# A change to a kernel

A Trainium2 kernel in Tile. Each change is traced through the code before it is run; then its result is given, and at the end why.

## The inputs

From the reference program:

~~~python
D_MODEL = 2048
BATCH = 1
SEQ = 256
DEPTH = 4
N_MIXERS = 3
EPS = 1e-6
A_GROUPS = ((128, 1), (512, 4), (2048, 16))
A_N_GROUPS = 3
A_HEADS_PER_GROUP = 8
A_HEAD_DIM = 128
A_WIDTH = A_HEADS_PER_GROUP * A_HEAD_DIM
A_QKV_COLS = 3 * A_N_GROUPS * A_WIDTH
A_IN_COLS = A_QKV_COLS + A_WIDTH
A_ROT_DIM = A_HEAD_DIM // 4
A_ROPE_THETA = 500000.0
A_BLOCK = 128
B_WIDTH = D_MODEL
B_CONV_WIDTH = 31
B_IN_COLS = 3 * B_WIDTH
C_QK_DIM = 256
C_HEADS = D_MODEL // C_QK_DIM
C_V_DIM = 2 * C_QK_DIM
C_QK_WIDTH = C_HEADS * C_QK_DIM
C_V_WIDTH = C_HEADS * C_V_DIM
C_IN_COLS = 2 * C_QK_WIDTH + 2 * C_V_WIDTH
C_CHUNK = 128
C_ROPE_THETA = 10000.0
N_A = (DEPTH + 2) // 3
N_B = (DEPTH + 1) // 3
N_C = DEPTH // 3
kernel_name = "hybrid_dilated_conv_retention_trunk"
_drawn_inputs = setup_inputs
def setup_inputs(seed: int = 0) -> dict:
    key = jax.random.key(seed)
    ks = jax.random.split(key, 16)
    f32 = jnp.float32
    def dense(k, shape, fan_in):
        return jax.random.normal(k, shape, f32) * (fan_in ** -0.5)
    x = jax.random.normal(ks[0], (BATCH, SEQ, D_MODEL), f32)
    offset = jax.random.randint(ks[1], (BATCH, 1), 0, 4096, dtype=jnp.int32)
    positions = (jnp.arange(SEQ, dtype=jnp.int32)[None, :] + offset).astype(jnp.int32)
    norm_w = 1.0 + 0.02 * jax.random.normal(ks[2], (DEPTH, D_MODEL), f32)
    final_norm_w = 1.0 + 0.02 * jax.random.normal(ks[3], (D_MODEL,), f32)
    a_w_in = dense(ks[4], (N_A, D_MODEL, A_IN_COLS), D_MODEL)
    a_w_out = dense(ks[5], (N_A, A_WIDTH, D_MODEL), A_WIDTH)
    b_w_in = dense(ks[6], (N_B, D_MODEL, B_IN_COLS), D_MODEL)
    b_conv_w = dense(ks[7], (N_B, B_CONV_WIDTH, B_WIDTH), B_CONV_WIDTH)
    b_conv_b = 0.01 * jax.random.normal(ks[8], (N_B, B_WIDTH), f32)
    b_ln_w = 1.0 + 0.02 * jax.random.normal(ks[9], (N_B, B_WIDTH), f32)
    b_ln_b = 0.01 * jax.random.normal(ks[10], (N_B, B_WIDTH), f32)
    b_w_out = dense(ks[11], (N_B, B_WIDTH, D_MODEL), B_WIDTH)
    c_w_in = dense(ks[12], (N_C, D_MODEL, C_IN_COLS), D_MODEL)
    c_w_out = dense(ks[13], (N_C, C_V_WIDTH, D_MODEL), C_V_WIDTH)
    return {"x": x, "positions": positions, "norm_w": norm_w, "final_norm_w": final_norm_w,
            "a_w_in": a_w_in, "a_w_out": a_w_out,
            "b_w_in": b_w_in, "b_conv_w": b_conv_w, "b_conv_b": b_conv_b,
            "b_ln_w": b_ln_w, "b_ln_b": b_ln_b, "b_w_out": b_w_out,
            "c_w_in": c_w_in, "c_w_out": c_w_out}
def setup_inputs(seed=0):
    import zlib
    import numpy as np
    out = dict(_drawn_inputs(seed))
    spreads = {}
    factors = {'final_norm_w': 2.944, 'b_conv_b': 5.45, 'b_ln_w': 5.218, 'b_ln_b': 8.0}
    for name, (base, spread) in spreads.items():
        noise = np.random.default_rng([zlib.crc32(name.encode()), seed]).standard_normal(out[name].shape)
        drawn = base * np.exp(spread * noise) if base else spread * noise
        out[name] = __import__('jax').numpy.asarray(drawn.astype(out[name].dtype))
    for name, factor in factors.items():
        out[name] = (out[name] * factor).astype(out[name].dtype)
    return out
~~~

## The kernel

This version passes the check below. Parts that the changes do not touch are left out, as marked.

~~~python
import math
from collections import deque
from contextlib import ExitStack
import numpy as np
import concourse.bass as bass
from concourse import mybir
from concourse._compat import with_exitstack
F32 = mybir.dt.float32
F32R = mybir.dt.float32r
I32 = mybir.dt.int32
AF = mybir.ActivationFunctionType
OP = mybir.AluOpType
PSUM = bass.MemoryType.PSUM
D = 2048
S = 256
KT = D // 128
EPS = 1e-6
NEG = -1e30
A_GCOLS = 3072
A_QKV = 9216
TAPS = 31
BUD = 4.7
BUD2 = 5.5
LOV = 46
PAD = TAPS - 1
NH_C = 8
TWO_PI = 2.0 * math.pi
PI_LO = 3.1415925
CW1 = 6.28125
CW2 = float(np.float32(math.floor((TWO_PI - CW1) * 2.0 ** 17) / 2.0 ** 17))
CW3 = float(np.float32(TWO_PI - CW1 - CW2))
MAGIC = 12582912.0
class Piece:
    def __init__(self, src, kk, n, mm, after=None, before=None, lo="v", budget=3.0):
        self.src, self.kk, self.n = src, kk, n
        self.mm, self.after, self.before, self.lo, self.budget = mm, after, before, lo, budget
        self.prep = None
@with_exitstack
def tile_hybrid_trunk(ctx: ExitStack, tc, x, positions, norm_w, final_norm_w, a_w_in, a_w_out,
                      b_w_in, b_conv_w, b_conv_b, b_ln_w, b_ln_b, b_w_out, c_w_in, c_w_out,
                      ident_d, mask_d, decay_d, freq_d, out):
    nc = tc.nc
    T, V, A, G = nc.tensor, nc.vector, nc.scalar, nc.gpsimd
    glob = ctx.enter_context(tc.tile_pool(name="glob", bufs=1))
    wpool = ctx.enter_context(tc.tile_pool(name="w", bufs=3))
    psum = ctx.enter_context(tc.tile_pool(name="psum", bufs=1, space=PSUM))
    ctx.enter_context(tc.manual_schedule())
    def ps_acc():
        return psum.tile([128, 512], F32, name="ps_acc", tag="acc", bufs=4)
    def ps_s():
        return psum.tile([128, 512], F32, name="ps_s", tag="s", bufs=2)
    def ps_t():
        return psum.tile([128, 512], F32, name="ps_t", tag="t", bufs=2)
    ident = glob.tile([128, 128], F32, name="ident")
    ones = glob.tile([128, 128], F32, name="ones")
    eps = glob.tile([128, 1], F32, name="eps")
    masks = glob.tile([128, 768], F32, name="masks")
    nw = glob.tile([128, KT, 4], F32, name="nw")
    bw = glob.tile([128, KT, 34], F32, name="bw")
    ropeA = glob.tile([32, 2, S], F32, name="ropeA")
    ropeC = glob.tile([128, 2, S], F32, name="ropeC")
    rstd = glob.tile([128, S], F32, name="rstd")
    rstd_p = glob.tile([128, S], F32, name="rstd_p")
    rcol = glob.tile([128, 2], F32, name="rcol")
    ssq = glob.tile([128, 2, S], F32, name="ssq")
    freq = glob.tile([128, 4], F32, name="freq")
    X = [glob.tile([128, 2, S], F32, name=f"x{i}") for i in range(8)]
    XHL = [glob.tile([128, 2, 2, S], F32R, name=f"xhl{i}") for i in range(8)]
    side, slow, rare = deque(), deque(), deque()
    scope = {}
    def open_scope(name, ntmp=5):
        def f():
            scope["ntmp"] = ntmp
            flush()
            if "stack" in scope:
                scope["stack"].close()
            st = ExitStack()
            scope["stack"] = st
            scope["pool"] = st.enter_context(tc.tile_pool(name=name, bufs=1, reuse_waits="tile"))
        return f
    def lt(shape, dt, tag, bufs=1):
        return scope["pool"].tile(shape, dt, name=tag, tag=tag, bufs=bufs)
    def tmp(shape):
        return lt(shape, F32, "tmp", scope["ntmp"])
    def push(cost, fn, brk=False, front=False):
        (side.appendleft if front else side.append)((cost, fn, brk))
    def pop(budget, avail):
        done = False
        while side and avail > 0 and (side[0][0] <= budget or not done):
            c, fn, brk = side.popleft()
            fn()
            done = True
            budget -= c
            avail -= 1
            if brk:
                break
    def flush():
        while side or slow or rare:
            for q in (slow, rare):
                if q:
                    q.popleft()()
            if side:
                side.popleft()[1]()
    def mm_ws(np_, p, kts, hold, xs, nb=1):
        def f(wh, wl):
            if p == 0:
                hold["ps"] = [ps_acc() for _ in range(nb)]
            last = p == np_ - 1
            kk = len(kts)
            order = [(nt, i) for nt in range(2 * nb) for i in range(kk)]
            if hold.get("kouter") and p == 0:
                order = [(nt, i) for i in range(kk) for nt in range(2 * nb)]
            for nt, i in order:
                xh, xl = xs(kts[i])
                ps = hold["ps"][nt // 2][:, (nt % 2) * S:(nt % 2 + 1) * S]
                w_h = wh[:, i, nt * 128:(nt + 1) * 128]
                w_l = wl[:, i, nt * 128:(nt + 1) * 128]
                st = p == 0 and nt % 2 == 0 and i == 0
                T.matmul(ps, w_h, xh, start=st, stop=False, skip_group_check=True)
                T.matmul(ps, w_h, xl, start=False, stop=False, skip_group_check=True)
                T.matmul(ps, w_l, xh, start=False, stop=last and i == kk - 1, skip_group_check=True)
        return f
    def mm_xs2(np_, p, kts, hold, xs):
        def f(wh, wl):
            if p == 0:
                hold["ps"] = [ps_acc()]
            kk = len(kts)
            for t in range(2):
                for i in range(kk):
                    ps = hold["ps"][0][:, t * 256:(t + 1) * 256]
                    xh, xl = (v[:, t * 128:(t + 1) * 128] for v in xs(kts[i]))
                    T.matmul(ps, xh, wh[:, i, :], start=p == 0 and t == 0 and i == 0, stop=False,
                             skip_group_check=True)
                    T.matmul(ps, xh, wl[:, i, :], start=False, stop=False, skip_group_check=True)
                    T.matmul(ps, xl, wh[:, i, :], start=False, stop=p == np_ - 1 and i == kk - 1,
                             skip_group_check=True)
        return f
    def mm_xs(np_, p, kts, hold, xs):
        def f(wh, wl):
            if p == 0:
                hold["ps"] = [ps_acc(), ps_acc()]
            kk = len(kts)
            order = [(i, t) for i in range(kk) for t in range(2)]
            if p == np_ - 1:
                order = [(i, t) for t in range(2) for i in range(kk)]
            for i, t in order:
                ps = hold["ps"][t]
                xh, xl = (v[:, t * 128:(t + 1) * 128] for v in xs(kts[i]))
                T.matmul(ps, xh, wh[:, i, :], start=p == 0 and i == 0, stop=False)
                T.matmul(ps, xh, wl[:, i, :], start=False, stop=False)
                T.matmul(ps, xl, wh[:, i, :], start=False, stop=p == np_ - 1 and i == kk - 1)
        return f
    def x_of(kt):
        return XHL[kt // 2][:, kt % 2, 0], XHL[kt // 2][:, kt % 2, 1]
    pieces = []
    def wslab(w, kt0, kk, c0, n):
        return w[kt0 * 128:(kt0 + kk) * 128, c0:c0 + n].rearrange("(k p) n -> p k n", p=128)
    def chunk_ws(w, c0, nk, after, xs=x_of, kt0=0, before=None, lo=lambda p: "v", budget=3.0, hold=None,
                 mm=None):
        hold = {} if hold is None else hold
        mm = mm or mm_ws
        np_ = nk // 8
        for p in range(np_):
            kts = list(range(p * 8, p * 8 + 8))
            pieces.append(Piece(wslab(w, kt0 + p * 8, 8, c0, 256), 8, 256, mm(np_, p, kts, hold, xs),
                                after=(lambda: after(hold["ps"][0])) if p == np_ - 1 else None,
                                before=before if p == 0 else None, lo=lo(p), budget=budget))
    def group_ws(w, c0, nk, after, xs, before=None, budget=3.0, lo=lambda p: "v"):
        holds = [{}, {}]
        np_ = nk // 4
        for p in range(np_):
            kts = list(range(p * 4, p * 4 + 4))
            for e in range(2):
                def done(e=e):
                    for b in range(2):
                        after(c0 // 256 + 2 * e + b, holds[e]["ps"][b])
                pieces.append(Piece(wslab(w, p * 4, 4, c0 + e * 512, 512), 4, 512,
                                    mm_ws(np_, p, kts, holds[e], xs, nb=2),
                                    after=done if p == np_ - 1 else None,
                                    before=before if p == 0 and e == 0 else None, lo=lo(p), budget=budget))
    def defer_first(n0, s1, s2, last=1):
        pieces[n0 + last].prep = s1
        def f(after=pieces[n0 + last].after):
            s2()
            after()
        pieces[n0 + last].after = None
        pieces[n0 + last + 1].prep = f
    def chunk_xs(w, c0, nk, after, xs=x_of, before=None, budget=3.0):
        hold = {}
        np_ = nk // 4
        for p in range(np_):
            kts = list(range(p * 4, p * 4 + 4))
            pieces.append(Piece(wslab(w, p * 4, 4, c0, 512), 4, 512, mm_xs(np_, p, kts, hold, xs),
                                after=(lambda: after(hold["ps"])) if p == np_ - 1 else None,
                                before=before if p == 0 else None, budget=budget))
    def row2(r):
        return r[:, None, :].to_broadcast([128, 2, S])
    def v3(ap):
        return ap.rearrange("p (n t) -> p n t", n=2)
    def norm_stats(perm_in, want_perm, want_col):
        def s1():
            ps = ps_t()
            for j in range(2):
                T.matmul(ps[:, 0:S], ones, ssq[:, j], start=j == 0, stop=j == 1)
            dst = rstd_p if perm_in else rstd
            A.activation(dst, ps[:, 0:S], AF.Sqrt, bias=eps)
            V.reciprocal(dst, dst)
            if want_perm and not perm_in:
                V.tensor_copy(rstd_p.rearrange("p (a b m) -> p a b m", a=4, b=4),
                              rstd.rearrange("p (m b a) -> p a b m", b=4, a=4))
        def s2():
            src = rstd_p if want_perm else rstd
            ps = ps_t()
            for t in range(2):
                T.transpose(ps[:, t * 128:(t + 1) * 128], src[:, t * 128:(t + 1) * 128], ident)
            V.tensor_copy(rcol, ps[:, 0:S].rearrange("p (t q) -> p t q", t=2)[:, :, 0])
        return s1, (s2 if want_col else None)
    def accum_ssq(c, sq):
        if c == 0:
            G.tensor_copy(ssq, sq)
        else:
            G.tensor_tensor(ssq, ssq, sq, op=OP.add)
    late = {}
    def new_x(c, ps, layer, perm):
        V.tensor_tensor(X[c], v3(ps), X[c], op=OP.add)
        if layer is None:
            return
        w = [nw[:, 2 * c + j, layer:layer + 1] for j in range(2)]
        hold = {}
        def hi():
            if perm:
                xw = hold["xw"] = tmp([128, 2, S])
                for j in range(2):
                    A.activation(xw[:, j].rearrange("p (a b m) -> p a b m", a=4, b=4),
                                 X[c][:, j].rearrange("p (m b a) -> p a b m", b=4, a=4), AF.Copy, scale=w[j])
                A.activation(XHL[c][:, :, 0], xw, AF.Copy)
            else:
                for j in range(2):
                    A.activation(XHL[c][:, j, 0], X[c][:, j], AF.Copy, scale=w[j])
            hold["sq"] = tmp([128, 2, S])
            A.activation(hold["sq"], X[c], AF.Square)
        def lo():
            if perm:
                V.tensor_tensor(XHL[c][:, :, 1], hold["xw"], XHL[c][:, :, 0].bitcast(F32), op=OP.subtract)
            else:
                for j in range(2):
                    V.scalar_tensor_tensor(XHL[c][:, j, 1], X[c][:, j], w[j], XHL[c][:, j, 0].bitcast(F32),
                                           op0=OP.mult, op1=OP.subtract)
            accum_ssq(c, hold["sq"])
        def both(prev):
            if prev:
                prev()
            hi()
        prev = late.pop("lo", None)
        if c < 7:
            late["lo"] = lo
            slow.append(lambda: both(prev))
        else:
            while slow:
                slow.popleft()()
            both(prev)
            lo()
    def rope_tables(dst, P, pos, f, sgn):
        a = tmp([128, S])[:P]
        n = tmp([128, S])[:P]
        V.tensor_scalar(a, pos, f, None, op0=OP.mult)
        V.tensor_scalar(n, a, 1.0 / TWO_PI, MAGIC, op0=OP.mult, op1=OP.add)
        V.tensor_scalar(n, n, MAGIC, None, op0=OP.subtract)
        for c in (CW1, CW2, CW3):
            V.scalar_tensor_tensor(a, n, -c, a, op0=OP.mult, op1=OP.add)
        V.tensor_scalar(a, a, PI_LO, -PI_LO, op0=OP.min, op1=OP.max)
        A.activation(n, a, AF.Sin, scale=0.5)
        A.activation(dst[:, 1], a, AF.Sin)
        V.tensor_tensor(n, n, n, op=OP.mult)
# ... lines 275 to 277 left out
    def load_pos(perm):
        pi = lt([128, S], I32, "tmp", scope["ntmp"])
        A.dma_start(pi, bass.AP(tensor=positions.tensor, offset=positions.offset, ap=[[0, 128], [1, S]]))
        pf = tmp([128, S])
        if perm:
            V.tensor_copy(pf.rearrange("p (a b m) -> p a b m", a=4, b=4),
                          pi.rearrange("p (m b a) -> p a b m", b=4, a=4))
        else:
            V.tensor_copy(pf, pi)
        return pf
    tc_open = []
    def layer_a(L, wi, wo, first, next_layer, final):
        st = {}
        VT, QK, ZT, OT = {}, {}, {}, {}
        def enter():
            open_scope("start" if first else f"a{L}", 7)()
            if first:
                start()
        def start():
# ... lines 297 to 302 left out
            for c4 in range(4):
                for t in range(2):
                    for a in range(2):
                        src = bass.AP(tensor=x.tensor, offset=x.offset + (2 * t + a) * D + c4 * 512,
                                      ap=[[4 * D, 4], [16 * D, 16], [1, 512]])
                        nc.sync.dma_start(xin[c4][a * 64:(a + 1) * 64, t, :], src)
                if c4 < 3:
                    load(c4)
# ... lines 311 to 316 left out
            B_ = {}
            def prep(c4):
# ... lines 319 to 325 left out
                for c in (2 * c4, 2 * c4 + 1):
# ... lines 327 to 330 left out
                    for j in range(2):
                        w = nw[:, 2 * c + j, L:L + 1]
                        V.scalar_tensor_tensor(XHL[c][:, j, 1], p3[:, j], w, XHL[c][:, j, 0].bitcast(F32),
                                               op0=OP.mult, op1=OP.subtract)
            def keep(c4):
                for c in (2 * c4, 2 * c4 + 1):
                    p3 = v3(B_[c])
                    sq = tmp([128, 2, S])
                    A.activation(sq, B_[c], AF.Square)
                    accum_ssq(c, sq)
                    for j in range(2):
                        V.tensor_copy(X[c][:, j].rearrange("p (m b a) -> p a b m", b=4, a=4),
                                      p3[:, j].rearrange("p (a b m) -> p a b m", a=4, b=4))
# ... lines 344 to 365 left out
        def params():
            pos, par = {}, []
            for h in range(2):
# ... lines 369 to 374 left out
                par.append(t)
            def turn(h):
                ps = ps_t()
                for i in range(8):
                    T.transpose(ps[:, i * 34:(i + 1) * 34], par[h][:, i * 128:(i + 1) * 128], ident[:34, :34])
                V.tensor_copy(bw[:, h * 8:(h + 1) * 8], ps[:, 0:272].rearrange("p (k c) -> p k c", c=34))
# ... lines 381 to 387 left out
        def after_v(g, half):
            def f(ps):
                v = lt([128, 2, 512], F32, "v", 7)
                VT[g, half] = v
                A.activation(v[:, 0], ps[0], AF.Copy, scale=rcol[:, 0:1])
                V.tensor_scalar(v[:, 1], ps[1], rcol[:, 1:2], None, op0=OP.mult)
            return f
        def after_qk(g, w, hp):
            def f(ps):
                q = lt([128, 2, S], F32, "qk", 8)
                QK[g, w, hp] = q
                V.tensor_tensor(q, v3(ps), row2(rstd_p), op=OP.mult)
                sw = tmp([128, 2, S])[:32]
                V.stream_shuffle(sw, q[:32], [(i + 16) % 32 for i in range(32)])
                G.tensor_tensor(q[:32], q[:32], ropeA[:, 0:1].to_broadcast([32, 2, S]), op=OP.mult)
                G.tensor_tensor(sw, sw, ropeA[:, 1:2].to_broadcast([32, 2, S]), op=OP.mult)
                G.tensor_tensor(q[:32], q[:32], sw, op=OP.add)
            return f
        def attention(hp):
            units = [(h, qt) for h in range(2) for qt in range(2)]
            U = {}
            scale = 128.0 ** -0.5
            def scores(u):
# ... lines 411 to 428 left out
                U[u] = p
            def turn(u):
                p = U[u]
                ps = ps_t()
                for b in range(4):
                    T.transpose(ps[:, b * 128:(b + 1) * 128], p[:, b * 128:(b + 1) * 128], ident)
                pt = tmp([128, 512])
                A.activation(pt, ps, AF.Copy)
                U[u] = pt
            def values(u):
# ... lines 439 to 447 left out
                blocks = [(0, 0, g0), (0, 1, g0 + 128), (1, qt, g1), (2, qt, g1 + 128)]
                for n, (g, kt, b) in enumerate(blocks):
                    T.matmul(ps, VT[g, hd // 4][:, kt, cs], pt[:, b:b + 128], start=n == 0, stop=n == 3)
                A.activation(o[:, h, qt * 128:(qt + 1) * 128], ps, AF.Copy)
            for n in range(7):
                def group(n=n):
                    if n >= 3:
                        values(units[n - 3])
                    if 2 <= n < 6:
                        turn(units[n - 2])
                    if n < 4:
                        scores(units[n])
                push(2.9, group, brk=True)
        def after_gate(hp):
            def f(ps):
                g = lt([128, 2, S], F32, "g", 3)
                V.tensor_tensor(g, v3(ps), row2(rstd_p), op=OP.mult)
                def z():
                    A.activation(g, g, AF.Silu)
                    zf = tmp([128, 2, S])
                    for h in range(2):
                        V.tensor_tensor(zf[:, h].rearrange("p (m b a) -> p a b m", b=4, a=4),
                                        OT[hp, "o"][:, h].rearrange("p (a b m) -> p a b m", a=4, b=4),
                                        g[:, h].rearrange("p (a b m) -> p a b m", a=4, b=4), op=OP.mult)
                    z_ = lt([128, 2, 2, S], F32R, "v", 7)
                    ZT[hp] = z_
                    A.activation(z_[:, :, 0], zf, AF.Copy)
                    V.tensor_tensor(z_[:, :, 1], zf, z_[:, :, 0].bitcast(F32), op=OP.subtract)
                push(1.5, z, front=hp < 3)
            return f
        s1, s2 = norm_stats(first, True, True)
        n0 = len(pieces)
        for i, (half, g) in enumerate((h, g) for h in range(2) for g in range(3)):
            chunk_xs(wi, g * A_GCOLS + 2048 + half * 512, KT, after_v(g, half), before=enter if i == 0 else None)
        defer_first(n0, s1, s2, 3)
        def qk(hp):
            for g in range(3):
                for w in range(2):
                    af = after_qk(g, w, hp)
                    if g == 2 and w == 1:
                        def af(ps, af=af):
                            af(ps)
                            attention(hp)
                    chunk_ws(wi, g * A_GCOLS + w * 1024 + hp * 256, KT, af)
        def gate(hp):
            chunk_ws(wi, A_QKV + hp * 256, KT, after_gate(hp), budget=4.6)
        for hp in range(4):
            qk(hp)
        for hp in range(4):
            gate(hp)
        def z_of(kt):
            return ZT[kt // 2][:, kt % 2, 0], ZT[kt // 2][:, kt % 2, 1]
        if not final:
            for c in range(8):
                chunk_ws(wo, c * 256, 8, lambda ps, c=c: new_x(c, ps, next_layer, False), xs=z_of,
                         before=flush if c == 0 else None, hold={"kouter": c == 0})
            return
        fin = {}
        def turn_x(c):
            def f():
                ps = ps_t()
                for j in range(2):
                    for t in range(2):
                        T.transpose(ps[:, (j * 2 + t) * 128:(j * 2 + t + 1) * 128],
                                    X[c][:, j, t * 128:(t + 1) * 128], ident)
                A.activation(X[c], ps, AF.Copy)
            return f
        def prep():
            for c in range(8):
                push(1.5, turn_x(c))
        pieces[n0].prep = prep
        def evict(c, t, ps):
            y = fin["y", c, t] = lt([128, 512], F32, "qk", 8)
            for e in range(2):
                V.tensor_tensor(y[:, e * 256:(e + 1) * 256].rearrange("p (j f) -> p j f", j=2),
                                ps[:, e * 256:(e + 1) * 256].rearrange("p (j f) -> p j f", j=2),
                                X[2 * c + e][:, :, t * 128:(t + 1) * 128], op=OP.add)
            A.activation(tmp([128, 512]), y, AF.Square, accum_out=fin["s"][:, t, c:c + 1])
            if c < 3:
                G.tensor_tensor(y, y, fin["fw", c // 2][:, c % 2], op=OP.mult)
        def finish(t):
            r = lt([128, 2], F32, "yr", 2)
            V.tensor_reduce(r[:, 0:1], fin["s"][:, t], mybir.AxisListType.X, OP.add)
            A.activation(r[:, 1:2], r[:, 0:1], AF.Sqrt, bias=eps, scale=1.0 / D)
            V.reciprocal(r[:, 1:2], r[:, 1:2])
            for c in (0, 2, 1, 3):
# ... lines 534 to 536 left out
                elif c == 0:
                    A.activation(y, y, AF.Copy, scale=r[:, 1:2])
                else:
                    V.tensor_scalar(y, y, r[:, 1:2], None, op0=OP.mult)
                nc.sync.dma_start(out[0, t * 128:(t + 1) * 128, c * 512:(c + 1) * 512], y)
        def after_out(c):
            def f(ps):
                for t in range(2):
                    evict(c, t, ps[t])
                    if c == 3:
                        finish(t)
            return f
        def enter_out():
            flush()
            fin["s"] = lt([128, 2, 4], F32, "ys")
            A.activation(lt([128, 1], F32, "warm"), eps, AF.Sqrt)
            for e in range(2):
                fw = fin["fw", e] = lt([128, 2, 512], F32, "v", 7)
                nc.sync.dma_start(fw, bass.AP(tensor=final_norm_w.tensor, offset=final_norm_w.offset + e * 1024,
                                              ap=[[0, 128], [1, 1024]]))
        for c in range(4):
            chunk_xs(wo, c * 512, 8, after_out(c), xs=z_of, before=enter_out if c == 0 else None)
    def layer_b(L, wi, wo, next_layer):
        CT, GT, ZT = {}, {}, {}
        ln = {}
        HEAD = 4
        def tok(ps, t):
            return ps[:, t * 256:(t + 1) * 256]
        def turn(src, dst):
            ps = ps_acc()
            for j in range(2):
                for t in range(2):
                    T.transpose(ps[:, j * S + t * 128:j * S + (t + 1) * 128], src[:, t, j * 128:(j + 1) * 128], ident)
            A.activation(dst, v3(ps), AF.Copy)
        def after_glu(c):
            def f(ps):
                sg = lt([128, 2, 256], F32, "sg", 2)
                for t in range(2):
                    A.activation(sg[:, t], tok(ps, t), AF.Sigmoid, scale=rcol[:, t:t + 1])
                ln["sg", c] = sg
            return f
        def after_val(c):
            def f(ps):
                sg = ln.pop(("sg", c))
                def m_():
                    for t in range(2):
                        V.scalar_tensor_tensor(sg[:, t], tok(ps, t), rcol[:, t:t + 1], sg[:, t],
                                               op0=OP.mult, op1=OP.mult)
                def t_():
                    u = lt([128, 2, PAD + S], F32, "u", 4)
                    G.memset(u[:, :, 0:PAD], 0.0)
                    turn(sg, u[:, :, PAD:])
                    conv(c, u)
                if c == 0:
                    m_()
                else:
                    slow.append(m_)
                slow.append(t_)
            return f
        def conv(c, u):
            ct = lt([128, 2, S], F32, "big", 19)
            CT[c] = ct
            st = {}
            def taps(k):
                def f():
                    if k == 0:
                        st["ps"] = [(ps_t if c % 2 else ps_s)() for _ in range(2)]
                    acc = [b[:, 0:S] for b in st["ps"]]
                    for j in range(2):
                        w = bw[:, 2 * c + j, k:k + 1]
                        src = u[:, j, k:k + S]
                        if k == 0:
                            A.activation(acc[j], src, AF.Identity, bias=bw[:, 2 * c + j, 31:32], scale=w)
                        else:
                            V.scalar_tensor_tensor(ct[:, j] if k == TAPS - 1 else acc[j], src, w, acc[j],
                                                   op0=OP.mult, op1=OP.add)
                return f
            for k in range(TAPS):
                push(0.78 if k else 0.1, taps(k))
                if k == 16 and c > 0:
                    push(0.0, lambda: rare.append(lambda: moments(c - 1)))
            if c == 7:
                layernorm()
        def add_to(key, src):
            if key in ln:
                G.tensor_tensor(ln[key], ln[key], src, op=OP.add)
            else:
                ln[key] = lt([128, 2, S], F32, key)
                G.tensor_copy(ln[key], src)
        D = {}
        def sq1(c, eng=None):
            D[c] = tmp([128, 2, S])
            (eng or G).tensor_tensor(D[c], CT[c], row2(ln["shift"]), op=OP.subtract)
        def sq2(c):
            A.activation(D[c], D[c], AF.Square)
        def sq3(c):
            add_to("lsq", D.pop(c))
        def moments(c):
            add_to("lsum", CT[c])
            if c == HEAD - 1:
                def mean():
                    ps = ln["ps"] = ps_acc()
                    for j in range(2):
                        T.matmul(ps[:, 0:S], ones, ln["lsum"][:, j], start=j == 0, stop=j == 1)
                def keep():
                    ln["shift"] = lt([128, S], F32, "shift")
                    A.activation(ln["shift"], ln["ps"][:, 0:S], AF.Copy, scale=8.0 / HEAD)
                rare.append(mean)
                rare.append(keep)
                for k in range(HEAD + 2):
                    def stage(k=k):
                        if k >= 2:
                            sq3(k - 2)
                        if 1 <= k <= HEAD:
                            sq2(k - 1)
                        if k < HEAD:
                            sq1(k)
                    rare.append(stage)
            elif c >= HEAD:
                for fn in (sq1, sq2, sq3):
                    rare.append(lambda fn=fn: fn(c))
        def layernorm():
            def st1():
                while rare:
                    rare.popleft()()
                sq1(7, V)
                sq2(7)
            def st2():
                for key, last in (("lsum", CT[7]), ("lsq", D[7])):
                    ps = ln["p" + key] = ps_acc()
                    for n, src in enumerate((ln[key][:, 0], ln[key][:, 1], last[:, 0], last[:, 1])):
                        T.matmul(ps[:, 0:S], ones, src, start=n == 0, stop=n == 3)
            def st3():
                mu = ln["mu"] = lt([128, S], F32, "mu")
                A.activation(mu, ln["plsum"][:, 0:S], AF.Copy)
                d = tmp([128, S])
                V.tensor_tensor(d, mu, ln["shift"], op=OP.subtract)
                V.tensor_tensor(d, d, d, op=OP.mult)
                r = ln["r"] = lt([128, S], F32, "lr")
                V.tensor_tensor(r, ln["plsq"][:, 0:S], d, op=OP.subtract)
                V.tensor_scalar(r, r, 0.0, None, op0=OP.max)
                A.activation(r, r, AF.Sqrt, bias=eps)
                V.reciprocal(r, r)
            push(1.0, st1, brk=True)
            push(1.0, st2, brk=True)
            push(2.0, st3, brk=True)
            def n1(c):
                (V if c < 2 else G).tensor_tensor(CT[c], CT[c], row2(ln["mu"]), op=OP.subtract)
                V.tensor_tensor(CT[c], CT[c], row2(ln["r"]), op=OP.mult)
            def n2(c):
                for j in range(2):
                    kt = 2 * c + j
                    A.activation(CT[c][:, j], CT[c][:, j], AF.Silu, bias=bw[:, kt, 33:34],
                                 scale=bw[:, kt, 32:33])
            def n3(c):
                V.tensor_tensor(CT[c], CT[c], GT[c], op=OP.mult)
                zh, zl = (lt([128, 2, S], F32R, "big", 19) for _ in range(2))
                ZT[c] = (zh, zl)
                A.activation(zh, CT[c], AF.Copy)
            def n4(c):
                zh, zl = ZT[c]
                V.tensor_tensor(zl, CT[c], zh.bitcast(F32), op=OP.subtract)
            def group(n):
                def f():
                    if n >= 2:
                        n4(n - 2)
                    if 1 <= n < 9:
                        n3(n - 1)
                    if n < 8:
                        n1(n)
                        n2(n)
                    if n >= 2:
                        ln["z"] = n - 2
                return f
            for n in range(10):
                push(2.0, group(n))
        def after_gate(c):
            def f(ps):
                sg = lt([128, 2, 256], F32, "sg", 2)
                for t in range(2):
                    A.activation(sg[:, t], tok(ps, t), AF.Silu, scale=rcol[:, t:t + 1])
                def t_():
                    GT[c] = lt([128, 2, S], F32, "big", 19)
                    turn(sg, GT[c])
                slow.append(t_)
            return f
        s1, s2 = norm_stats(False, False, True)
        n0 = len(pieces)
        def lo(p):
            return "g" if 6 <= len(pieces) - n0 < LOV else "v"
        for c in range(8):
            chunk_ws(wi, 2048 + c * 256, KT, after_glu(c), before=open_scope(f"b{L}") if c == 0 else None,
                     lo=lo, budget=BUD, mm=mm_xs2)
            chunk_ws(wi, c * 256, KT, after_val(c), lo=lo, budget=BUD, mm=mm_xs2)
        defer_first(n0, s1, s2)
        for c in range(8):
            chunk_ws(wi, 4096 + c * 256, KT, after_gate(c), lo=lo, budget=BUD2, mm=mm_xs2)
        def z_of(kt):
            return ZT[kt // 2][0][:, kt % 2], ZT[kt // 2][1][:, kt % 2]
        def ready():
            while slow:
                slow.popleft()()
            while ln.get("z", -1) < 1:
                side.popleft()[1]()
        for g in range(2):
            group_ws(wo, g * 1024, KT, lambda c, ps: new_x(c, ps, next_layer, False), z_of,
                     before=ready if g == 0 else None, budget=5.0)
    def layer_c(L, wi, wo, next_layer):
        st, ZT = {}, {}
        def enter():
            open_scope(f"c{L}")()
            st["rope"] = lt([128, 2, S], F32, "rope")
        def fold():
            for i in range(2):
                V.tensor_tensor(st["rope"][:, i], ropeC[:, i], rstd, op=OP.mult)
        def after_qk(h, w):
            def f(ps):
                o = lt([128, 2, S], F32, "qk", 3)
                st[w, h] = o
                m1 = tmp([128, 2, S])
                m2 = tmp([128, 2, S])
                V.tensor_tensor(m1, v3(ps), st["rope"][:, 0:1].to_broadcast([128, 2, S]), op=OP.mult)
                V.tensor_tensor(m2, v3(ps), st["rope"][:, 1:2].to_broadcast([128, 2, S]), op=OP.mult)
                V.tensor_tensor(o[:, 0], m1[:, 0], m2[:, 1], op=OP.subtract)
                V.tensor_tensor(o[:, 1], m1[:, 1], m2[:, 0], op=OP.add)
                if w == 0:
                    dc = lt([128, 384], F32, "dec", 2)
                    A.dma_start(dc, decay_d[h])
                    st["d", h] = dc
            return f
        def split(x, shape, tag):
            hi, lo = lt(shape, F32R, tag + "h"), lt(shape, F32R, tag + "l")
            A.activation(hi, x, AF.Copy)
            V.tensor_tensor(lo, x, hi.bitcast(F32), op=OP.subtract)
            return hi, lo
        def after_v(h):
            def f(ps):
                v = lt([128, 2, 512], F32, "v")
                m = lt([128, 4], F32, "vm", 2)
                for t in range(2):
                    A.activation(v[:, t], ps[t], AF.Copy, scale=rcol[:, t:t + 1], accum_out=m[:, t:t + 1])
                V.tensor_scalar(m[:, 2:4], m[:, 0:2], 1.0 / 512, None, op0=OP.mult)
                for t in range(2):
                    V.tensor_scalar(v[:, t], v[:, t], m[:, 2 + t:3 + t], None, op0=OP.subtract)
                st["v", h] = v
                retention(h)
            return f
        def after_gate(h):
            def f(ps):
                g = st["g", h] = lt([128, 2, 512], F32, "g")
                for t in range(2):
                    A.activation(g[:, t], ps[t], AF.Silu, scale=rcol[:, t:t + 1])
                if h == 7:
                    gated(h)
            return f
        def retention(h):
            def r0():
                st["vs", h] = split(st.pop(("v", h)), [128, 2, 512], "v")
            def r1():
                q, k = st.pop((0, h)), st.pop((1, h))
                ps = ps_s()
                for d in range(2):
                    T.matmul(ps[:, 0:256], k[:, d, 0:128], q[:, d, :], start=d == 0, stop=d == 1,
                             skip_group_check=True)
                for d in range(2):
                    T.matmul(ps[:, 256:384], k[:, d, 128:256], q[:, d, 128:256], start=False, stop=d == 1,
                             skip_group_check=True)
                s_ = lt([128, 384], F32, "s")
                V.tensor_tensor(s_, ps[:, 0:384], st.pop(("d", h)), op=OP.mult)
                st["s", h] = split(s_, [128, 384], "s")
            def r2():
                (vh, vl), (sh, sl) = st.pop(("vs", h)), st.pop(("s", h))
                o = st["o", h] = [ps_t(), ps_t()]
                for t in range(2):
                    for j in range(t + 1):
                        c = j * 256 + (t - j) * 128
                        for n, (a, b) in enumerate(((sh, vh), (sh, vl), (sl, vh))):
                            T.matmul(o[t], a[:, c:c + 128], b[:, j], start=j == 0 and n == 0,
                                     stop=j == t and n == 2)
                r = st["r", h] = lt([128, 4], F32, "ro", 2)
                for t in range(2):
                    A.activation(tmp([128, 512]), o[t], AF.Square, accum_out=r[:, t:t + 1])
                A.activation(r[:, 2:4], r[:, 0:2], AF.Sqrt, bias=eps, scale=1.0 / 512)
                V.reciprocal(r[:, 2:4], r[:, 2:4])
            push(1.3, r0)
            push(2.5, r1, brk=True)
            push(2.9, r2, brk=True)
            if h < 7:
                gated(h)
        def gated(h):
            def r3():
                g, o, r = st["g", h], st.pop(("o", h)), st.pop(("r", h))
                for t in range(2):
                    V.scalar_tensor_tensor(g[:, t], o[t], r[:, 2 + t:3 + t], g[:, t], op0=OP.mult, op1=OP.mult)
            def r4():
                g = st.pop(("g", h))
                for half in range(2):
                    ps = ps_s()
                    for j in range(2):
                        for t in range(2):
                            c = half * 256 + j * 128
                            T.transpose(ps[:, j * S + t * 128:j * S + (t + 1) * 128], g[:, t, c:c + 128], ident)
                    z_ = ZT[2 * h + half] = lt([128, 2, 2, S], F32R, "z", 6)
                    A.activation(z_[:, :, 0], v3(ps), AF.Copy)
                    V.tensor_tensor(z_[:, :, 1], v3(ps), z_[:, :, 0].bitcast(F32), op=OP.subtract)
            push(2.5, r3, brk=True)
            push(2.5, r4, brk=True)
        s1, s2 = norm_stats(False, False, True)
        def head(h, before):
            chunk_ws(wi, h * 256, KT, after_qk(h, 0), before=before)
            chunk_ws(wi, 2048 + h * 256, KT, after_qk(h, 1))
            parts = [lambda: chunk_xs(wi, 8192 + h * 512, KT, after_gate(h)),
                     lambda: chunk_xs(wi, 4096 + h * 512, KT, after_v(h))]
            for f in parts if h < 7 else parts[::-1]:
                f()
        def outp(p):
            def z_of(kt):
                z = ZT[4 * p + kt // 2]
                return z[:, kt % 2, 0], z[:, kt % 2, 1]
            need = 4 * p + 3
            for c in range(8):
                nl = next_layer if p == 3 else None
                chunk_ws(wo, c * 256, 8, lambda ps, c=c, nl=nl: new_x(c, ps, nl, True), xs=z_of, kt0=8 * p,
                         before=(lambda: ensure(need)) if c == 0 else None, hold={"kouter": c == 0 and p == 3})
        def ensure(i):
            while i not in ZT:
                side.popleft()[1]()
# ... lines 864 to 874 left out
    N = len(pieces)
    raw, split = {}, {}
    def load(i):
        if i < N:
            p = pieces[i]
            raw[i] = wpool.tile([128, p.kk, p.n], F32, name="raw", tag="raw", bufs=3)
            nc.sync.dma_start(raw[i], p.src)
    def cut(i, parts=1):
        if i < N:
            p = pieces[i]
            wh = wpool.tile([128, p.kk, p.n], F32R, name="wh", tag="wh", bufs=3)
            wl = wpool.tile([128, p.kk, p.n], F32R, name="wl", tag="wl", bufs=3)
# ... lines 887 to 894 left out
    for i in range(N):
# ... lines 896 to 905 left out
        if p.prep:
            p.prep()
        avail, waiting = len(side), (len(slow), len(rare))
        if p.after:
            p.after()
        pop(p.budget, avail)
        for q, n in zip((slow, rare), waiting):
            if n and q:
                q.popleft()()
    flush()
    scope["stack"].close()
_INS = ["x", "positions", "norm_w", "final_norm_w", "a_w_in", "a_w_out", "b_w_in", "b_conv_w", "b_conv_b",
# ... lines 918 to 921 left out
    tok = (idx % 16) * 16 + ((idx // 16) % 4) * 4 + idx // 64
    dist = tok[:, None] - tok[None, :]
    def band(window, dil):
        return (dist >= 0) & (dist <= window) & (dist % dil == 0)
# ... lines 926 to 938 left out
    def inv(rot, theta):
        e = -np.arange(0, rot, 2, dtype=np.float32) / np.float32(rot)
        return np.power(theta, e.astype(np.float64)).astype(np.float32)
# ... lines 942 to 948 left out
def kernel(**inputs):
# ... lines 950 to 954 left out
    for name, a in [(n, inputs[n]) for n in _INS] + list(_constants().items()):
        a = np.ascontiguousarray(a)
        arrays[f"in_{name}_dram"] = a
        args.append(nc.dram_tensor(f"in_{name}_dram", a.shape, mybir.dt.from_np(a.dtype), kind="ExternalInput").ap())
    args.append(nc.dram_tensor("out_0_dram", (1, S, D), F32, kind="ExternalOutput").ap())
# ... lines 960 to 964 left out
~~~

## The check

Each version is built for the chip and then run in the instruction-level simulator with its race detector on. The run must end, and the outputs must be finite and agree with the reference within bounds. A version can fail by a data race, a semaphore race, a deadlock, NaN or inf, wrong values, a read of memory that it has not written, or a refusal by the build. The simulator fills memory that was never written with NaN and refuses most reads of bytes that still belong to an earlier tile. Tile gives a tile its slot at its first write; tiles of one tag take their slots in the order in which the code first writes them, while other ready work may be reordered; a deadlock over slots is found when the kernel is built. The race detector takes semaphore waits and drains, with what follows from them, as order. Queue order serves between TensorE's matmuls and transposes, except in the row-tile case below; on another engine it does not order a compute instruction's write after an earlier compute instruction's read, whatever the distance. It also counts as data races, when nothing orders them, two engines on one PSUM bank and 32-partition quadrant, reads included; two matmuls from different row tiles of one tiling mode into one bank and quadrant; and two Pool instructions in which different Q7 cores both read or both write the same 16 partitions, the cores being counted from each operand's start partition. A wait on an engine's compute instruction covers its earlier compute instructions. Most reads of SBUF or PSUM bytes last written under another tensor's name are refused, padding included.

## Change 1, to the kernel above

~~~diff
--- before.py
+++ after.py
@@ -22,6 +22,7 @@
 BUD = 4.7
 BUD2 = 5.5
 LOV = 46
+NARROW = 4
 PAD = TAPS - 1
 NH_C = 8
 TWO_PI = 2.0 * math.pi
@@ -185,14 +186,14 @@
             after()
         pieces[n0 + last].after = None
         pieces[n0 + last + 1].prep = f
-    def chunk_xs(w, c0, nk, after, xs=x_of, before=None, budget=3.0):
+    def chunk_xs(w, c0, nk, after, xs=x_of, before=None, lo=lambda p: "v", budget=3.0):
         hold = {}
         np_ = nk // 4
         for p in range(np_):
             kts = list(range(p * 4, p * 4 + 4))
             pieces.append(Piece(wslab(w, p * 4, 4, c0, 512), 4, 512, mm_xs(np_, p, kts, hold, xs),
                                 after=(lambda: after(hold["ps"])) if p == np_ - 1 else None,
-                                before=before if p == 0 else None, budget=budget))
+                                before=before if p == 0 else None, lo=lo(p), budget=budget))
     def row2(r):
         return r[:, None, :].to_broadcast([128, 2, S])
     def v3(ap):
@@ -561,40 +562,41 @@
         ln = {}
         HEAD = 4
         def tok(ps, t):
-            return ps[:, t * 256:(t + 1) * 256]
+            return ps[t] if isinstance(ps, list) else ps[:, t * 256:(t + 1) * 256]
         def turn(src, dst):
             ps = ps_acc()
             for j in range(2):
                 for t in range(2):
                     T.transpose(ps[:, j * S + t * 128:j * S + (t + 1) * 128], src[:, t, j * 128:(j + 1) * 128], ident)
             A.activation(dst, v3(ps), AF.Copy)
-        def after_glu(c):
+        def after_glu(c, n):
             def f(ps):
-                sg = lt([128, 2, 256], F32, "sg", 2)
+                sg = lt([128, 2, 512], F32, "sg", 2)[:, :, :256 * n]
                 for t in range(2):
                     A.activation(sg[:, t], tok(ps, t), AF.Sigmoid, scale=rcol[:, t:t + 1])
                 ln["sg", c] = sg
             return f
-        def after_val(c):
+        def after_val(c, n):
             def f(ps):
                 sg = ln.pop(("sg", c))
                 def m_():
                     for t in range(2):
                         V.scalar_tensor_tensor(sg[:, t], tok(ps, t), rcol[:, t:t + 1], sg[:, t],
                                                op0=OP.mult, op1=OP.mult)
-                def t_():
-                    u = lt([128, 2, PAD + S], F32, "u", 4)
+                def t_(e):
+                    u = lt([128, 2, PAD + S], F32, "u", 5)
                     G.memset(u[:, :, 0:PAD], 0.0)
-                    turn(sg, u[:, :, PAD:])
-                    conv(c, u)
+                    turn(sg[:, :, e * 256:(e + 1) * 256], u[:, :, PAD:])
+                    conv(c + e, u)
                 if c == 0:
                     m_()
                 else:
                     slow.append(m_)
-                slow.append(t_)
+                for e in range(n):
+                    slow.append(lambda e=e: t_(e))
             return f
         def conv(c, u):
-            ct = lt([128, 2, S], F32, "big", 19)
+            ct = lt([128, 2, S], F32, "big", 18)
             CT[c] = ct
             st = {}
             def taps(k):
@@ -635,14 +637,12 @@
             add_to("lsum", CT[c])
             if c == HEAD - 1:
                 def mean():
-                    ps = ln["ps"] = ps_acc()
+                    ps = ps_acc()
                     for j in range(2):
                         T.matmul(ps[:, 0:S], ones, ln["lsum"][:, j], start=j == 0, stop=j == 1)
-                def keep():
                     ln["shift"] = lt([128, S], F32, "shift")
-                    A.activation(ln["shift"], ln["ps"][:, 0:S], AF.Copy, scale=8.0 / HEAD)
+                    A.activation(ln["shift"], ps[:, 0:S], AF.Copy, scale=8.0 / HEAD)
                 rare.append(mean)
-                rare.append(keep)
                 for k in range(HEAD + 2):
                     def stage(k=k):
                         if k >= 2:
@@ -662,18 +662,19 @@
                 sq1(7, V)
                 sq2(7)
             def st2():
-                for key, last in (("lsum", CT[7]), ("lsq", D[7])):
-                    ps = ln["p" + key] = ps_acc()
+                ps = v3(ps_acc())
+                for i, (key, last) in enumerate((("lsum", CT[7]), ("lsq", D[7]))):
+                    ln["p" + key] = ps[:, i]
                     for n, src in enumerate((ln[key][:, 0], ln[key][:, 1], last[:, 0], last[:, 1])):
-                        T.matmul(ps[:, 0:S], ones, src, start=n == 0, stop=n == 3)
+                        T.matmul(ps[:, i], ones, src, start=n + i == 0, stop=n == 3, skip_group_check=True)
             def st3():
                 mu = ln["mu"] = lt([128, S], F32, "mu")
-                A.activation(mu, ln["plsum"][:, 0:S], AF.Copy)
+                A.activation(mu, ln["plsum"], AF.Copy)
                 d = tmp([128, S])
                 V.tensor_tensor(d, mu, ln["shift"], op=OP.subtract)
                 V.tensor_tensor(d, d, d, op=OP.mult)
                 r = ln["r"] = lt([128, S], F32, "lr")
-                V.tensor_tensor(r, ln["plsq"][:, 0:S], d, op=OP.subtract)
+                V.tensor_tensor(r, ln["plsq"], d, op=OP.subtract)
                 V.tensor_scalar(r, r, 0.0, None, op0=OP.max)
                 A.activation(r, r, AF.Sqrt, bias=eps)
                 V.reciprocal(r, r)
@@ -690,7 +691,7 @@
                                  scale=bw[:, kt, 32:33])
             def n3(c):
                 V.tensor_tensor(CT[c], CT[c], GT[c], op=OP.mult)
-                zh, zl = (lt([128, 2, S], F32R, "big", 19) for _ in range(2))
+                zh, zl = (lt([128, 2, S], F32R, "big", 18) for _ in range(2))
                 ZT[c] = (zh, zl)
                 A.activation(zh, CT[c], AF.Copy)
             def n4(c):
@@ -712,25 +713,29 @@
                 push(2.0, group(n))
         def after_gate(c):
             def f(ps):
-                sg = lt([128, 2, 256], F32, "sg", 2)
-                for t in range(2):
-                    A.activation(sg[:, t], tok(ps, t), AF.Silu, scale=rcol[:, t:t + 1])
-                def t_():
-                    GT[c] = lt([128, 2, S], F32, "big", 19)
-                    turn(sg, GT[c])
-                slow.append(t_)
+                sg = lt([128, 2, 512], F32, "sg", 2)
+                for t in range(2):
+                    A.activation(sg[:, t], ps[t], AF.Silu, scale=rcol[:, t:t + 1])
+                def t_(e):
+                    GT[c + e] = lt([128, 2, S], F32, "big", 18)
+                    turn(sg[:, :, e * 256:(e + 1) * 256], GT[c + e])
+                for e in range(2):
+                    slow.append(lambda e=e: t_(e))
             return f
         s1, s2 = norm_stats(False, False, True)
         n0 = len(pieces)
         def lo(p):
             return "g" if 6 <= len(pieces) - n0 < LOV else "v"
-        for c in range(8):
-            chunk_ws(wi, 2048 + c * 256, KT, after_glu(c), before=open_scope(f"b{L}") if c == 0 else None,
+        for c in range(NARROW):
+            chunk_ws(wi, 2048 + c * 256, KT, after_glu(c, 1), before=open_scope(f"b{L}") if c == 0 else None,
                      lo=lo, budget=BUD, mm=mm_xs2)
-            chunk_ws(wi, c * 256, KT, after_val(c), lo=lo, budget=BUD, mm=mm_xs2)
+            chunk_ws(wi, c * 256, KT, after_val(c, 1), lo=lo, budget=BUD, mm=mm_xs2)
         defer_first(n0, s1, s2)
-        for c in range(8):
-            chunk_ws(wi, 4096 + c * 256, KT, after_gate(c), lo=lo, budget=BUD2, mm=mm_xs2)
+        for c in range(NARROW, 8, 2):
+            chunk_xs(wi, 2048 + c * 256, KT, after_glu(c, 2), lo=lo, budget=BUD)
+            chunk_xs(wi, c * 256, KT, after_val(c, 2), lo=lo, budget=BUD)
+        for c in range(0, 8, 2):
+            chunk_xs(wi, 4096 + c * 256, KT, after_gate(c), lo=lo, budget=BUD2)
         def z_of(kt):
             return ZT[kt // 2][0][:, kt % 2], ZT[kt // 2][1][:, kt % 2]
         def ready():
~~~

### Trace

1. The hunks in order.
   - `NARROW = 4` is a new constant.
   - `chunk_xs` gains `lo`, passed to `Piece`.
   - `tok` accepts a list of banks.
   - `after_glu` and `after_val` take `n`. Tag `sg` grows to [128,2,512], `u` goes from 4 to 5 slots, `big` from 19 to 18, and `t_(e)` runs once per 256-column half.
   - `mean` absorbs `keep`.
   - `st2` puts both sums in one `acc` bank, and `st3` reads its halves.
   - `after_gate` handles two chunks per call.
   - The loops issue glu/val for c = 0..3 narrow, c = 4,6 wide, and gates 0,2,4,6 wide.

2. `lo` and piece counts. Narrow: 4 × 2 chunks × 2 pieces = 16. Wide glu/val: 4 chunks × 4 = 16. Gates: 4 × 4 = 16. The total is 48, as before (24 × 2), so `6 <= len(pieces) - n0 < LOV` covers the same indices. Slabs are 4×512 instead of 8×256, both 8192 B. The body of `cut` is left out; its handling of "g" on a 4×512 slab is not guessed at. Other callers get "v".

3. Shapes and columns. Wide glu c=4 reads columns 3072..3583, that is chunks 4 and 5; val c=4 reads 1024..1535; gate c=0 reads 4096..4607. `chunk_xs` hands over the list `hold["ps"]`, so `tok` gives `ps[t]` [128,512], matching `sg[:, t]` with n=2. A narrow chunk hands over one tile, sliced to 256, matching `[:, :, :256]`. `turn` receives a 256-wide view and takes j*128 inside it. `conv(c + e)` covers 4..7, so `if c == 7: layernorm()` still fires from c=6, e=1. The lambdas bind `e=e`. Closed.

4. `mm_xs` groups. Each t has its own bank, with `start=p == 0 and i == 0` first in it and 512 fp32 columns, exactly one bank. Legal.

5. SBUF, bytes per partition. Globals: small tiles, about 14816, plus X 16384 and XHL 32768, make 63968. Weights: 9 × 8192 = 73728. Layer B: sg 8192, u 5 × 2288 = 11440 (11520 if rounded to 32), big 18 × 2048 = 36864, tmp 10240, lsum and lsq 4096, shift, mu and lr 3072; that is 73984. The sum is 211680. The Trainium skill's SBUF page gives 224 − 16, about 208 KiB usable. It fits by about 1,200 B.

6. Does a sixth `u` get written before an old one is free? Pieces are numbered from n0. Budget 4.7 pops six taps a piece (6 × 0.78 = 4.68; with the 0.1 tap, also six), and budget 5.5 pops seven. `waiting` is taken before `after`, so a slow item runs one piece later at the earliest. The convs are opened at pieces 4, 9, 13, 17, 25, 26, 33, 34. Conv 0 ends at 10, conv 1 at 15, conv 2 at 20, conv 3 at 25, conv 4 at 31, conv 5 at 35, conv 6 at 40, conv 7 at 44. At most three are live (pieces 34 and 35: convs 5, 6, 7). Five slots suffice. The `s`/`t` banks alternate by parity in FIFO order, and c=4,5 keep that parity.

7. `sg`, two slots. At piece 13 sg2 (turned at 13) and sg3 are live: two. sg for glu 4 is written at 19, turned at 25 and 26; glu 6's at 27, turned at 33 and 34; gate 0's at 35, turned at 36 and 37; gate 2's at 39. Never three.

8. `acc`, four slots, is the tightest place. Can a turn ask for a bank while four are held?
   - Piece 24: val 4 still holds two and glu 6 takes two, total four. Slow was empty at 23, so its head is `m_`; it frees val's two before `t_(0)` at 25.
   - Piece 32: val 6 two, gate 0 two; the head is again `m_`. Turns follow at 33 and 34 with two or three in use.
   - Piece 16: val 3 one, glu 4 two; `m_` at 16, the turn at 17.
   - `mean`: conv 4's k=16 tap runs in piece 28, `moments(3)` at 29, `mean` at 30, where val 6 holds two. It now evicts its bank within the same function.
   - Piece 44: gate 6 takes two, a turn uses one; four taps then `st1` with brk. Piece 45: `st2` takes one, and the GT5 turn takes one, 2 + 1 + 1 = 4. `st3` frees its bank at 46.
   - The four-bank `group_ws` comes after `ready`, which empties slow and has passed `st3`.

   These counts rest on slots being handed out from whichever are free. Closed by count.

9. `big`, 18 slots. `ready` empties slow, giving GT6 and GT7; groups 0 and 1 fit in piece 47. At that point CT 8, GT0..5 and zh0 make 15. GT0 dies with `n3(0)`, so GT6 and GT7 bring 16. Group 2 writes zl0 (17), and after `n4(0)` CT0 is free; zh1 and zl1 find slots. Each later group frees a CT and a GT before it needs two. GT[0] was set at piece 36, so `n3(0)` meets no missing key.

10. The shared bank in `st2`. `start=n + i == 0` is true only for the first lsum matmul. The Trainium skill's PSUM page says that clears the bits of the whole 2 KiB bank, and a later group in disjoint columns overwrites on clear bits. The lsum sums occupy columns 0..255 and the lsq ones 256..511, so lsq's first matmul overwrites and the next three add, and lsum is already finished. Only one starts; no partial sum is lost.

11. Collisions in that bank. All eight matmuls are issued before `A.activation(mu, ...)`; Tile serializes a same-bank pair of different engines within a tensor, so ScalarE waits for them. VectorE reads `plsq` only after `d`, which needs `mu`, written by that ScalarE read. The two reads cannot overlap. The operand pair is one PSUM, one SBUF. Legal.

12. Moved work: `shift` is written inside `mean`, before `stage(0)`'s `sq1`, being earlier in `rare`. `ln["ps"]` has no remaining printed reader. tmp stays at three D tiles per stage within five slots. `moments(6)`, queued during conv 7, is drained by `st1` before `st2` reads lsum and lsq.

13. Weighing. No fault was found. The riskiest new use is the `acc` demand at pieces 24, 32 and 45, exactly four banks; `slow.append(m_)` ahead of the turns, and the one-bank `ps = v3(ps_acc())`, close it. SBUF fits with about 1,200 B left. Residual doubt sits in a slot-order deadlock and in the unseen `cut`. The forecast is a pass.

Verdict before the run: it passes the check (chance of passing: 85 in 100).

### Result

The version passed the check.

## Why change 1 passed

A near version deadlocked:

~~~text
DeadlockException: Deadlock detected!
Tile ps_acc_7770 (needed by I-7771, InstMatmult from kernel.py::570) is waiting for a slot of tag 'acc' of pool 'psum' (bufs=4); all of that tag's slots are held by ps_acc_7676, ps_acc_7677, ps_acc_7759, ps_acc_7764.
Tile raw_7804 (needed by I-7805, InstDMACopy from kernel.py::887) is waiting for a slot of tag 'raw' (without tag= or offset=, a tile's tag is its name) of pool 'w' (bufs=3); all of that tag's slots are held by raw_7655, raw_7706, raw_7757.
If the tiles on a line above must be live at the same time, raise bufs= for their tag or give some of them another tag.
  line 966, in kernel: with _tile.TileContext(nc) as tc:
~~~

From that version to this one:

~~~diff
--- before.py
+++ after.py
@@ -20,5 +20,5 @@
 A_QKV = 9216
 TAPS = 31
-BUD = 5.0
+BUD = 4.7
 BUD2 = 5.5
 LOV = 46
@@ -638,12 +638,10 @@
             if c == HEAD - 1:
                 def mean():
-                    ps = ln["ps"] = ps_acc()
+                    ps = ps_acc()
                     for j in range(2):
                         T.matmul(ps[:, 0:S], ones, ln["lsum"][:, j], start=j == 0, stop=j == 1)
-                def keep():
                     ln["shift"] = lt([128, S], F32, "shift")
-                    A.activation(ln["shift"], ln["ps"][:, 0:S], AF.Copy, scale=8.0 / HEAD)
+                    A.activation(ln["shift"], ps[:, 0:S], AF.Copy, scale=8.0 / HEAD)
                 rare.append(mean)
-                rare.append(keep)
                 for k in range(HEAD + 2):
                     def stage(k=k):
@@ -665,16 +663,17 @@
                 sq2(7)
             def st2():
-                for key, last in (("lsum", CT[7]), ("lsq", D[7])):
-                    ps = ln["p" + key] = ps_acc()
+                ps = v3(ps_acc())
+                for i, (key, last) in enumerate((("lsum", CT[7]), ("lsq", D[7]))):
+                    ln["p" + key] = ps[:, i]
                     for n, src in enumerate((ln[key][:, 0], ln[key][:, 1], last[:, 0], last[:, 1])):
-                        T.matmul(ps[:, 0:S], ones, src, start=n == 0, stop=n == 3)
+                        T.matmul(ps[:, i], ones, src, start=n + i == 0, stop=n == 3, skip_group_check=True)
             def st3():
                 mu = ln["mu"] = lt([128, S], F32, "mu")
-                A.activation(mu, ln["plsum"][:, 0:S], AF.Copy)
+                A.activation(mu, ln["plsum"], AF.Copy)
                 d = tmp([128, S])
                 V.tensor_tensor(d, mu, ln["shift"], op=OP.subtract)
                 V.tensor_tensor(d, d, d, op=OP.mult)
                 r = ln["r"] = lt([128, S], F32, "lr")
-                V.tensor_tensor(r, ln["plsq"][:, 0:S], d, op=OP.subtract)
+                V.tensor_tensor(r, ln["plsq"], d, op=OP.subtract)
                 V.tensor_scalar(r, r, 0.0, None, op0=OP.max)
                 A.activation(r, r, AF.Sqrt, bias=eps)
~~~

The tightest place is the `acc` tag, with four slots, at the piece numbered 45 in layer B. The last gate chunk holds two banks from `hold["ps"] = [ps_acc(), ps_acc()]` at piece 44 until its `after` at piece 47. `push(1.0, st2, brk=True)` ends the pop there, so `st3`, which reads the sums, waits for the next piece. Meanwhile `slow` still holds the GT5 turn, which calls `ps_acc()`. With `ps = v3(ps_acc())` the demand is 2 + 1 + 1 = 4.

The near version called `ps_acc()` once per key, so the demand was 2 + 2 + 1 = 5. Its message lists ps_acc_7676 and ps_acc_7677, likely the gate pair, and ps_acc_7759 and ps_acc_7764, likely the lsum and lsq banks. Each leaves room for four matmuls; 7769 is likely the GT tile. Tile ps_acc_7770 is needed by the instruction from line 570, which by the hunk header's count is the `T.transpose` in `turn`. The other two differences do not remove this fault: with `BUD = 5.0` a recount still puts `st2` at piece 45, and `mean` has run long before it. The `raw` wait follows from the stopped weight stream. The slot rule comes from the message.

Sharing is sound because `start=n + i == 0` is true once. By the skill's PSUM page, `first_mm` clears the bits of the whole bank, and lsq's first matmul overwrites its clear columns without disturbing the finished lsum data.

The trace in hindsight. Step 8 decided it: "`st2` takes one, and the GT5 turn takes one, 2 + 1 + 1 = 4" is the exact place where the near version needed five. Step 10 closes the shared bank's accumulation bits, and step 11 its readers.

Step 9 is false in "Each later group frees a CT and a GT before it needs two": `group` runs `n4(n - 2)` first, so zl is written while its CT still lives. The peak is 17 of 18, so the tag still fits.

Step 2 left `cut` on a 4×512 slab open. The result settles that for this checker, along with the slot-order doubt and the SBUF margin of about 1,200 B. Nothing was run on a chip.

To carry over. When a change makes matmul chunks hold two PSUM banks instead of one, recount the tag piece by piece, adding deferred turns and any bank whose reader sits behind a `brk`. When sums then share a bank, check that no matmul there starts while another sum in that bank and quadrant is still open.
